# A change to a kernel

A Trainium2 kernel in Tile. Each change is traced through the code before it is run; then its result is given, and at the end why.

## The inputs

From the reference program:

~~~python
D_MODEL = 2048
BATCH = 1
SEQ = 256
DEPTH = 2
GRID_W = 64
POOL_WINDOWS = (2, 4, 8, 16)
POOL_GROUPS = 4
POOL_GROUP_W = D_MODEL // 16
POOL_W = POOL_GROUPS * POOL_GROUP_W
ATT_HEAD_DIM = 128
ATT_HEADS = (D_MODEL - POOL_W) // ATT_HEAD_DIM
ATT_KV_HEADS = 4
ATT_GROUP = ATT_HEADS // ATT_KV_HEADS
Q_W = ATT_HEADS * ATT_HEAD_DIM
KV_W = ATT_KV_HEADS * ATT_HEAD_DIM
Q_BLOCK = 128
ROPE_THETA = 10000.0
AB_IN_W = POOL_W + Q_W + 2 * KV_W
AB_OUT_W = POOL_W + Q_W
MLSTM_HEADS = 8
MLSTM_HEAD_DIM = D_MODEL // MLSTM_HEADS
MLSTM_W = MLSTM_HEADS * MLSTM_HEAD_DIM
MLSTM_CHUNK = 64
C_IN_W = 4 * MLSTM_W + 4 * MLSTM_HEADS
FORGET_BIAS = 3.0
D_FF = 5632
CONV_WIDTH = 3
NORM_EPS = 1e-6
kernel_name = "hybrid_pool_gqa_mlstm_convffn_encoder"
_drawn_inputs = setup_inputs
def setup_inputs(seed: int = 0) -> dict:
    key = jax.random.key(seed)
    ks = jax.random.split(key, 20)
    n_even = (DEPTH + 1) // 2
    n_odd = DEPTH // 2
    f32 = jnp.float32
    def dense(k, shape, fan_in):
        return jax.random.normal(k, shape, f32) * (fan_in ** -0.5)
    def gain(k, shape):
        return 1.0 + 0.02 * jax.random.normal(k, shape, f32)
    x = jax.random.normal(ks[0], (BATCH, SEQ, D_MODEL), f32)
    norm_mix = gain(ks[1], (DEPTH, D_MODEL))
    norm_ffn = gain(ks[2], (DEPTH, D_MODEL))
    w_in_ab = dense(ks[3], (n_even, D_MODEL, AB_IN_W), D_MODEL)
    pool_w = dense(ks[4], (n_even, POOL_GROUPS, POOL_GROUP_W, POOL_GROUP_W), POOL_GROUP_W)
    pool_scale = gain(ks[5], (n_even, POOL_W))
    q_norm = gain(ks[6], (n_even, ATT_HEAD_DIM))
    k_norm = gain(ks[7], (n_even, ATT_HEAD_DIM))
    w_out_ab = dense(ks[8], (n_even, AB_OUT_W, D_MODEL), AB_OUT_W)
    w_in_c = dense(ks[9], (n_odd, D_MODEL, C_IN_W), D_MODEL)
    gate_base = jnp.array([0.0, FORGET_BIAS, 0.0, FORGET_BIAS], f32)[None, :, None]
    b_gate_c = (gate_base + 0.1 * jax.random.normal(ks[10], (n_odd, 4, MLSTM_HEADS), f32)).reshape(
        n_odd, 4 * MLSTM_HEADS
    )
    h_norm_c = gain(ks[11], (n_odd, MLSTM_W))
    w_out_c = dense(ks[12], (n_odd, MLSTM_W, D_MODEL), MLSTM_W)
    w_up = dense(ks[13], (DEPTH, D_MODEL, 2 * D_FF), D_MODEL)
    conv_w = dense(ks[14], (DEPTH, CONV_WIDTH, 2 * D_FF), CONV_WIDTH)
    conv_b = 0.02 * jax.random.normal(ks[15], (DEPTH, 2 * D_FF), f32)
    w_down = dense(ks[16], (DEPTH, D_FF, D_MODEL), D_FF)
    return {
        "x": x,
        "norm_mix": norm_mix,
        "norm_ffn": norm_ffn,
        "w_in_ab": w_in_ab,
        "pool_w": pool_w,
        "pool_scale": pool_scale,
        "q_norm": q_norm,
        "k_norm": k_norm,
        "w_out_ab": w_out_ab,
        "w_in_c": w_in_c,
        "b_gate_c": b_gate_c,
        "h_norm_c": h_norm_c,
        "w_out_c": w_out_c,
        "w_up": w_up,
        "conv_w": conv_w,
        "conv_b": conv_b,
        "w_down": w_down,
    }
def setup_inputs(seed=0):
    import zlib
    import numpy as np
    out = dict(_drawn_inputs(seed))
    spreads = {}
    factors = {'pool_scale': 4.151,
     'q_norm': 8.0,
     'k_norm': 8.0,
     'h_norm_c': 23.05,
     'norm_ffn': 3.138,
     'conv_b': 3.208}
    for name, (base, spread) in spreads.items():
        noise = np.random.default_rng([zlib.crc32(name.encode()), seed]).standard_normal(out[name].shape)
        drawn = base * np.exp(spread * noise) if base else spread * noise
        out[name] = jnp.asarray(drawn.astype(out[name].dtype))
    for name, factor in factors.items():
        out[name] = (out[name] * factor).astype(out[name].dtype)
    return out
~~~

## The kernel

This version passes the check below. Parts that the changes do not touch are left out, as marked.

~~~python
from contextlib import ExitStack
import numpy as np
import concourse.bass as bass
import concourse.tile as tile
from concourse import mybir
from concourse._compat import with_exitstack
F32 = mybir.dt.float32
F32R = mybir.dt.float32r
AF = mybir.ActivationFunctionType
ALU = mybir.AluOpType
AX = mybir.AxisListType
PSUM = bass.MemoryType.PSUM
P = 128
D = 2048
S = 256
KT = D // P
GRID_W = 64
THETA = 10000.0
EPS = 1e-6
HD = 128
HEADS = 12
KVH = 4
GROUP = HEADS // KVH
WINDOWS = (2, 4, 8, 16)
MH = 8
MD = 256
DFF = 5632
FT = DFF // P
FCH = [8, 8, 8, 8, 8, 4]
CH = 8
NEG = -1.0e30
ATT_PARTS = [[4 + h for h in range(8)], [0, 1, 2, 3], [4 + h for h in range(8, 12)]]
ML_PARTS = [list(range(12)), list(range(12, 16))]
C_GAIN = 0
C_ID = 64
C_ONE = C_ID + P
C_CONV = C_ONE + P
C_PSC = C_CONV + 2 * 88 * 4
C_HN = C_PSC + 4
NC_ALL = C_HN + 16
A_QN = 0
A_COS = A_QN + 512
A_PW = A_COS + 512
A_INV = A_PW + 512
NC_ATT = A_INV + 1024
M_MSK = 0
M_BG = M_MSK + 512
NC_ML = M_BG + 32
class Stream:
    def __init__(self, nc, wpool, spool, srcs, load_ahead, split_ahead):
        self.nc, self.wpool, self.spool, self.srcs = nc, wpool, spool, srcs
        self.la, self.sa = load_ahead, split_ahead
        self.w, self.hl = {}, {}
        self.n_load = self.n_split = self.at = 0
    def _load(self):
        i = self.n_load
        w = self.wpool.tile([P, CH * P], F32, tag="w", name=f"w{i}")
        self.nc.sync.dma_start(w, self.srcs[i])
        self.w[i] = w
        self.n_load += 1
    def _split(self):
        i = self.n_split
        w = self.w.pop(i)
        hl = self.spool.tile([P, 2, CH * P], F32R, tag="hl", name=f"hl{i}")
        self.nc.scalar.copy(hl[:, 0, :], w)
        self.nc.vector.tensor_sub(hl[:, 1, :], w, hl[:, 0, :].bitcast(F32))
        self.hl[i] = hl
        self.n_split += 1
    def ahead(self, i):
        n = len(self.srcs)
        while self.n_load < min(n, i + self.la + 1):
            if self.n_load >= self.n_split + self.la - self.sa + 1:
                self._split()
            self._load()
        while self.n_split < min(n, i + self.sa + 1):
            self._split()
    def next(self):
        i = self.at
        self.ahead(i)
        self.at += 1
        return self.hl.pop(i)
@with_exitstack
def trunk(ctx: ExitStack, tc: tile.TileContext, xT, call, catt, cml, wgate, weights, out):
    nc = tc.nc
    v, a, g, pe = nc.vector, nc.scalar, nc.gpsimd, nc.tensor
    def pool(name, bufs, **kw):
        return ctx.enter_context(tc.tile_pool(name=name, bufs=bufs, **kw))
    cp = pool("const", 1)
    xp = pool("xres", 1)
    actp = pool("act", 1)
    wp = pool("wraw", 6)
    sp = pool("wsplit", 4)
    smp = pool("small", 2)
    mmp = pool("mm", 2, space=PSUM)
    psp = pool("ps", 4, space=PSUM)
    cst = cp.tile([P, NC_ALL], F32, tag="call", name="cst")
    a.dma_start(cst[:, :C_CONV], call[:, :C_CONV])
    x = xp.tile([P, KT, S], F32, tag="x", name="x")
    st = Stream(nc, wp, sp, weights, 5, 2)
    for i in range(4):
        nc.sync.dma_start(x[:, 4 * i : 4 * i + 4, :], xT[:, 4 * i : 4 * i + 4, :])
        st.n_load < 3 and st._load()
    a.dma_start(cst[:, C_CONV:], call[:, C_CONV:])
    ident = cst[:, C_ID : C_ID + P]
    ones = cst[:, C_ONE : C_ONE + P]
    def gain(n, k):
        c = C_GAIN + n * KT + k
        return cst[:, c : c + 1]
    def mm(out_, lhsT, rhs, start, stop):
        pe.matmul(out_, lhsT, rhs, start=start, stop=stop, skip_group_check=True)
    def rsqrt(ss, n, scale, name):
        t = smp.tile([P, n], F32, tag=f"rv{n}", name=f"rv_{name}")
        v.tensor_scalar(t, ss, scale, EPS, ALU.mult, ALU.add)
        y = smp.tile([P, n], F32, tag=f"ry{n}", name=f"ry_{name}")
        g.tensor_tensor(y, t, mhalf[:, :n], ALU.pow)
        e = smp.tile([P, n], F32, tag=f"re{n}", name=f"re_{name}")
        v.tensor_mul(e, y, y)
        v.tensor_mul(e, e, t)
        v.tensor_scalar(e, e, -0.5, 1.5, ALU.mult, ALU.add)
        v.tensor_mul(e, e, y)
        return e
    mhalf = cp.tile([P, 8], F32, tag="mhalf", name="mhalf")
    v.memset(mhalf, -0.5)
    class Norm:
        def __init__(self, n):
            self.n = n
            self.xx = actp.tile([P, KT, 2, S], F32R, tag="A", name=f"xx{n}")
            self.acc = smp.tile([P, S], F32, tag="acc", name=f"acc{n}")
            self.done = 0
        def add(self, k, cnt):
            n = self.n
            for j in range(k, k + cnt):
                a.activation(self.xx[:, j, 0, :], x[:, j, :], AF.Copy, scale=gain(n, j))
                v.scalar_tensor_tensor(
                    self.xx[:, j, 1, :], x[:, j, :], gain(n, j),
                    self.xx[:, j, 0, :].bitcast(F32), ALU.mult, ALU.subtract)
                if self.done == 0:
                    a.activation(self.acc, x[:, j, :], AF.Square)
                else:
                    sq = smp.tile([P, S], F32, tag="sq", name=f"sq{n}_{j}")
                    a.activation(sq, x[:, j, :], AF.Square)
                    g.tensor_add(self.acc, self.acc, sq)
                self.done += 1
        def finish(self):
            n = self.n
            pt = psp.tile([P, 512], F32, tag="ps", name=f"nps{n}")
            for t in range(2):
                mm(pt[:, t : t + 1], self.acc[:, t * P : t * P + P], ones[:, 0:1], True, True)
            self.rcol = rsqrt(pt[:, 0:2], 2, 1.0 / D, f"n{n}")
            dg = smp.tile([P, 2, P], F32, tag="sq", name=f"dg{n}")
            for t in range(2):
                v.tensor_scalar_mul(dg[:, t, :], ident, self.rcol[:, t : t + 1])
            pr = psp.tile([P, 512], F32, tag="ps", name=f"npr{n}")
            mm(pr[:, 0:S], ones, dg.rearrange("p a b -> p (a b)"), True, True)
            self.R = smp.tile([P, S], F32, tag="R", name=f"R{n}")
            v.tensor_copy(self.R, pr[:, 0:S])
    def stat_group(act, kts, name):
        ps = mmp.tile([P, 2, 2, S], F32, tag="mm", name=name)
        stat_part(ps, act, kts, True, True)
        return ps
    def stat_part(ps, act, kts, first, last):
        n = len(kts)
        hl = None
        for i, k in enumerate(kts):
            if i % 4 == 0:
                hl = st.next()
            src = act(k)
            for m in range(2):
                c = ((i % 4) * 2 + m) * P
                mm(ps[:, m].rearrange("p a b -> p (a b)"), hl[:, 0, c : c + P],
                   src.rearrange("p a b -> p (a b)"), first and i == 0, False)
                mm(ps[:, m, 1, :], hl[:, 1, c : c + P], src[:, 0, :], False, last and i == n - 1)
    def mov_group(act, name):
        ps = mmp.tile([P, 2, 512], F32, tag="mm", name=name)
        hl = None
        for k in range(KT):
            if k % 2 == 0:
                hl = st.next()
            src = act(k)
            c = (k % 2) * 512
            for t in range(2):
                xh, xl = src[:, 0, t * P : t * P + P], src[:, 1, t * P : t * P + P]
                mm(ps[:, t, :], xh, hl[:, 0, c : c + 512], k == 0, False)
                mm(ps[:, t, :], xh, hl[:, 1, c : c + 512], False, False)
                mm(ps[:, t, :], xl, hl[:, 0, c : c + 512], False, k == KT - 1)
        return ps
    def gather(tp, ps, name):
        tb = tp.tile([P, 2, S], F32, tag="tb", name=f"tb_{name}")
        a.copy(tb, ps[:, :, 1, :])
        v.tensor_add(tb, ps[:, :, 0, :], tb)
        return tb
    def bc(ap, n):
        return ap.unsqueeze(1).to_broadcast([ap.shape[0], n, ap.shape[1]])
    def out_proj(cat, norm, tp, name, parts):
        pss = [mmp.tile([P, 2, 2, S], F32, tag="mm", name=f"op{name}_{i}") for i in range(2)]
        for i, kts in enumerate(parts):
            for ps in pss:
                stat_part(ps, cat, kts, i == 0, i == len(parts) - 1)
        for d2 in range(KT // 2):
            ps = pss[d2] if d2 < 2 else stat_group(cat, sum(parts, []), f"op{name}_{d2}")
            u = gather(tp, ps, f"op{name}_{d2}")
            xs = x[:, 2 * d2 : 2 * d2 + 2, :]
            g.tensor_add(xs, xs, u)
            norm.add(2 * d2, 2)
    def attention_layer(norm, nxt):
        with ExitStack() as es:
            def lp(name, bufs):
                return es.enter_context(tc.tile_pool(name=name, bufs=bufs, reuse_waits="tile"))
            kp, tp, t1p = lp("att_c", 1), lp("att_t", 2), lp("att_1", 1)
            kc = tp.tile([P, A_PW], F32, tag="rot", name="katt")
            a.dma_start(kc, catt[:, :A_PW])
            catb = [actp.tile([P, 8, 2, S], F32R, tag=f"B{i}", name=f"cat{i}") for i in range(2)]
            def cat(k):
                return catb[k // 8][:, k % 8]
            tab = kp.tile([P, 4, 2, P], F32, tag="tab", name="tab")
            for i in range(4):
                gn = kc[:, A_QN + i * P : A_QN + (i + 1) * P]
                tr = kc[:, A_COS + (i % 2) * 2 * P : A_COS + (i % 2 + 1) * 2 * P]
                g.tensor_mul(tab[:, i], tr.rearrange("p (t d) -> p t d", t=2), bc(gn, 2))
            def block(ps, ti, dst, name):
                rot = tp.tile([P, 2, 512], F32, tag="rot", name=f"rot_{name}")
                for t in range(2):
                    q0 = tp.tile([P, 512], F32, tag="q0", name=f"q0_{name}{t}")
                    a.activation(q0, ps[:, t, :], AF.Copy, scale=norm.rcol[:, t : t + 1])
                    sq = t1p.tile([P, 512], F32, tag="qsq", name=f"qsq_{name}{t}")
                    g.tensor_mul(sq, q0, q0)
                    ss = smp.tile([P, 4], F32, tag="qss", name=f"qss_{name}{t}")
                    v.tensor_reduce(ss, sq.rearrange("p (h d) -> p h d", h=4), AX.X, ALU.add)
                    rq = rsqrt(ss, 4, 1.0 / HD, f"q{name}{t}")
                    t2 = t1p.tile([P, 512], F32, tag="qt2", name=f"qt2_{name}{t}")
                    q4 = q0.rearrange("p (h a b c) -> p h a b c", h=4, a=2, b=2)
                    o4 = t2.rearrange("p (h a b c) -> p h a b c", h=4, a=2, b=2)
                    gs = tab[:, ti + 1, t].rearrange("p (a b c) -> p a b c", a=2, b=2)
                    for b in range(2):
                        gb = gs[:, :, b, :].unsqueeze(1).to_broadcast([P, 4, 2, 32])
                        v.tensor_mul(o4[:, :, :, b, :], q4[:, :, :, 1 - b, :], gb)
                    r = rot[:, t, :]
                    g.tensor_mul(r.rearrange("p (h d) -> p h d", h=4),
                                 q0.rearrange("p (h d) -> p h d", h=4), bc(tab[:, ti, t], 4))
                    g.tensor_add(r, r, t2)
                    r4 = r.rearrange("p (h d) -> p h d", h=4)
                    v.tensor_mul(r4, r4, rq.unsqueeze(2).to_broadcast([P, 4, P]))
                for h2 in range(2):
                    tr = psp.tile([P, 2, S], F32, tag="ps", name=f"tr_{name}{h2}")
                    for h in range(2):
                        for t in range(2):
                            c = (2 * h2 + h) * P
                            pe.transpose(tr[:, h, t * P : t * P + P], rot[:, t, c : c + P], ident)
                    d = dst(h2)
                    a.copy(d[:, 0], tr)
                    v.tensor_sub(d[:, 1], tr, d[:, 0].bitcast(F32))
            def head(h, qt, hh, kt, vt):
                kv = h // GROUP
                sc = psp.tile([P, 2, S], F32, tag="ps", name=f"sc{h}")
                for t in range(2):
                    q_h = qt[:, 0, hh, t * P : t * P + P]
                    q_l = qt[:, 1, hh, t * P : t * P + P]
                    mm(sc[:, t, :], q_h, kt[:, 0, kv, :], t == 0, False)
                    mm(sc[:, t, :], q_h, kt[:, 1, kv, :], False, False)
                    mm(sc[:, t, :], q_l, kt[:, 0, kv, :], False, t == 1)
                scale = HD ** -0.5
                mx = smp.tile([P, 2], F32, tag="mx", name=f"mx{h}")
                v.tensor_reduce(mx, sc, AX.X, ALU.max)
                v.tensor_scalar_mul(mx, mx, -scale)
                pr = tp.tile([P, 2, S], F32, tag="pr", name=f"pr{h}")
                sm = smp.tile([P, 2], F32, tag="sm", name=f"sm{h}")
                for t in range(2):
                    a.activation(pr[:, t, :], sc[:, t, :], AF.Exp, bias=mx[:, t : t + 1], scale=scale,
                                 accum_out=sm[:, t : t + 1])
                v.reciprocal(sm, sm)
                for t in range(2):
                    v.tensor_scalar_mul(pr[:, t, :], pr[:, t, :], sm[:, t : t + 1])
                tr = psp.tile([P, 2, S], F32, tag="ps", name=f"ptr{h}")
                for s_ in range(2):
                    for t in range(2):
                        pe.transpose(tr[:, s_, t * P : t * P + P], pr[:, t, s_ * P : s_ * P + P], ident)
                pt = tp.tile([P, 2, 2, S], F32R, tag="pt", name=f"pt{h}")
                a.copy(pt[:, 0], tr)
                v.tensor_sub(pt[:, 1], tr, pt[:, 0].bitcast(F32))
                ov = psp.tile([P, 2, S], F32, tag="ps", name=f"ov{h}")
                for s_ in range(2):
                    v_h = vt[:, 0, s_, kv * P : kv * P + P]
                    v_l = vt[:, 1, s_, kv * P : kv * P + P]
                    mm(ov[:, 0, :], v_h, pt[:, 0, s_, :], s_ == 0, False)
                    mm(ov[:, 0, :], v_h, pt[:, 1, s_, :], False, False)
                    mm(ov[:, 0, :], v_l, pt[:, 0, s_, :], False, s_ == 1)
                c = cat(4 + h)
                a.copy(c[:, 0, :], ov[:, 0, :])
                v.tensor_sub(c[:, 1, :], ov[:, 0, :], c[:, 0, :].bitcast(F32))
            def xx(k):
                return norm.xx[:, k]
            ps = mov_group(xx, "kproj")
            norm.finish()
            kt = kp.tile([P, 2, 4, S], F32R, tag="kt", name="kt")
            block(ps, 2, lambda h2: kt[:, :, 2 * h2 : 2 * h2 + 2, :], "k")
            vt = kp.tile([P, 2, 2, 512], F32R, tag="vt", name="vt")
            for qb in range(3):
                ps = mov_group(xx, f"qproj{qb}")
                qt = [tp.tile([P, 2, 2, S], F32R, tag="qt", name=f"qt{qb}{i}") for i in range(2)]
                block(ps, 0, lambda h2: qt[h2], f"q{qb}")
                if qb == 0:
                    ps = mov_group(xx, "vproj")
                    vf = tp.tile([P, 2, 512], F32, tag="rot", name="vf")
                    for t in range(2):
                        a.activation(vf[:, t, :], ps[:, t, :], AF.Copy, scale=norm.rcol[:, t : t + 1])
                    a.copy(vt[:, 0], vf)
                    v.tensor_sub(vt[:, 1], vf, vt[:, 0].bitcast(F32))
                for hh in range(4):
                    head(qb * 4 + hh, qt[hh // 2], hh % 2, kt, vt)
            pw = tp.tile([P, 4, P], F32, tag="rot", name="pw")
            a.dma_start(pw.rearrange("p g d -> p (g d)"), catt[:, A_PW : A_PW + 512])
            inv = tp.tile([P, 4, S], F32, tag="rot", name="inv")
            a.dma_start(inv.rearrange("p g d -> p (g d)"), catt[:, A_INV:])
            for g2 in range(2):
                ps = stat_group(xx, list(range(KT)), f"pool{g2}")
                u = gather(tp, ps, f"pool{g2}")
                v.tensor_mul(u, u, bc(norm.R, 2))
                py = psp.tile([P, 2, S], F32, tag="ps", name=f"py{g2}")
                for j in range(2):
                    gi = 2 * g2 + j
                    w = WINDOWS[gi]
                    pad = tp.tile([P, S + 16], F32, tag="q0", name=f"pad{gi}")
                    v.memset(pad, 0.0)
                    v.tensor_copy(pad[:, 8 : 8 + S], u[:, j, :])
                    n, ln = 1, S + 16
                    cur = pad
                    while n < w:
                        nx = t1p.tile([P, S + 16], F32, tag=("qsq", "qt2")[n.bit_length() % 2], name=f"w{gi}_{n}")
                        ln -= n
                        v.tensor_add(nx[:, :ln], cur[:, :ln], cur[:, n : n + ln])
                        cur, n = nx, 2 * n
                    o = 8 - w // 2
                    ms = tp.tile([P, S], F32, tag="pr", name=f"ms{gi}")
                    v.tensor_mul(ms, cur[:, o : o + S], inv[:, gi])
                    v.tensor_sub(ms, ms, u[:, j, :])
                    mm(py[:, j, :], pw[:, gi, :], ms, True, True)
                    ys = tp.tile([P, S], F32, tag="pr", name=f"ys{gi}")
                    a.activation(ys, py[:, j, :], AF.Copy, scale=cst[:, C_PSC + gi : C_PSC + gi + 1])
                    c = cat(gi)
                    a.copy(c[:, 0, :], ys)
                    v.tensor_sub(c[:, 1, :], ys, c[:, 0, :].bitcast(F32))
            out_proj(cat, nxt, tp, "0", ATT_PARTS)
    def mlstm_layer(norm, nxt):
        with ExitStack() as es:
            def lp(name, bufs):
                return es.enter_context(tc.tile_pool(name=name, bufs=bufs, reuse_waits="tile"))
            kp, tp, t1p = lp("ml_c", 1), lp("ml_t", 2), lp("ml_1", 1)
            kc = kp.tile([P, NC_ML], F32, tag="kc", name="kml")
            a.dma_start(kc, cml)
            wgf = t1p.tile([P, KT, 32], F32, tag="vf", name="wgf")
            a.dma_start(wgf, wgate)
            wg = t1p.tile([P, KT, 2, 32], F32R, tag="at", name="wg")
            a.copy(wg[:, :, 0, :], wgf)
            v.tensor_sub(wg[:, :, 1, :], wgf, wg[:, :, 0, :].bitcast(F32))
            identr = kp.tile([P, P], F32R, tag="identr", name="identr")
            a.copy(identr, ident)
            catb = [actp.tile([P, 8, 2, S], F32R, tag=f"B{i}", name=f"mcat{i}") for i in range(2)]
            def cat(k):
                return catb[k // 8][:, k % 8]
            def xx(k):
                return norm.xx[:, k]
            def gates():
                ps = psp.tile([P, 2, 2, 32], F32, tag="ps", name="gps")
# ... lines 364 to 371 left out
                gb = kp.tile([P, 2, 32], F32, tag="gb", name="gb")
                a.copy(gb, ps[:, :, 1, :])
                v.tensor_add(gb, ps[:, :, 0, :], gb)
                gp = kp.tile([P, 2, 2, 40], F32, tag="gp", name="gp")
# ... lines 376 to 384 left out
                rows = psp.tile([P, 2, S], F32, tag="ps", name="rows")
# ... lines 386 to 390 left out
                Q = slice(0, 40)
                ra = t1p.tile([40, 4, S], F32, tag="vf", name="rows_a")
                rb = t1p.tile([40, 4, S], F32, tag="at", name="rows_b")
# ... lines 394 to 409 left out
                gr = kp.tile([40, 2, S], F32R, tag="gr", name="gr")
                a.copy(gr[:, 0], gg)
                v.tensor_sub(gr[:, 1], gg, gr[:, 0].bitcast(F32))
                cols = psp.tile([P, 2, 2, 40], F32, tag="ps", name="cols")
# ... lines 414 to 418 left out
                mc = kp.tile([P, 2, 8, 2, 2], F32, tag="mc", name="mc")
# ... lines 420 to 424 left out
            def scaled(ps, name, scale, hl):
                u = gather(tp, ps, name)
                v.scalar_tensor_tensor(u, u, scale, bc(norm.R, 2), ALU.mult, ALU.mult)
                if not hl:
                    return u
                r = tp.tile([P, 2, 2, S], F32R, tag=name[0] + "hl", name=f"hl_{name}")
                a.copy(r[:, 0], u)
                v.tensor_sub(r[:, 1], u, r[:, 0].bitcast(F32))
                return r
# ... lines 434 to 439 left out
            def scores(h, q, kk, gr, mc):
                G = psp.tile([P, 2, S], F32, tag="ps", name=f"G{h}")
# ... lines 442 to 446 left out
                arg = t1p.tile([P, 6 * P], F32, tag="arg", name=f"arg{h}")
# ... lines 448 to 451 left out
                qk = psp.tile([P, 2, S], F32, tag="ps", name=f"qk{h}")
# ... lines 453 to 458 left out
                den = smp.tile([P, 4], F32, tag="den", name=f"den{h}")
# ... lines 460 to 462 left out
                r = smp.tile([P, 4], F32, tag="denr", name=f"denr{h}")
# ... lines 464 to 466 left out
                A = t1p.tile([P, 2, S], F32, tag="Amat", name=f"A{h}")
# ... lines 468 to 472 left out
                tr = psp.tile([P, 2, S], F32, tag="ps", name=f"atr{h}")
# ... lines 474 to 476 left out
                at = t1p.tile([P, 2, 2, S], F32R, tag="at", name=f"at{h}")
# ... lines 478 to 480 left out
            def values(h, at, vt, hh):
                av = psp.tile([P, 2, MD], F32, tag="ps", name=f"av{h}")
# ... lines 483 to 489 left out
                ss = smp.tile([P, 2], F32, tag="hss", name=f"hss{h}")
                hn = t1p.tile([P, 2, MD], F32, tag="hn", name=f"hn{h}")
# ... lines 492 to 494 left out
                for t in range(2):
                    a.activation(hn[:, t, :], av[:, t, :], AF.Copy, scale=r[:, t : t + 1])
                return hn
            def gated(h, hn, og):
                tr = psp.tile([P, 2, S], F32, tag="ps", name=f"htr{h}")
                for e in range(2):
                    for t in range(2):
                        pe.transpose(tr[:, e, t * P : t * P + P], hn[:, t, e * P : e * P + P], ident)
                y = t1p.tile([P, 2, S], F32, tag="y", name=f"y{h}")
                for e in range(2):
                    c = C_HN + 2 * h + e
                    v.scalar_tensor_tensor(y[:, e, :], tr[:, e, :], cst[:, c : c + 1], og[:, e, :],
                                           ALU.mult, ALU.mult)
                dst = catb[h // 4][:, (2 * h) % 8 : (2 * h) % 8 + 2]
                a.copy(dst[:, :, 0, :], y)
                v.tensor_sub(dst[:, :, 1, :], y, dst[:, :, 0, :].bitcast(F32))
            gr = mc = None
            for hp in range(MH // 2):
                ps = mov_group(xx, f"mv{hp}")
                if hp == 0:
                    norm.finish()
                vf = t1p.tile([P, 2, 512], F32, tag="vf", name=f"mvf{hp}")
                for t in range(2):
                    a.activation(vf[:, t, :], ps[:, t, :], AF.Copy, scale=norm.rcol[:, t : t + 1])
                vt = t1p.tile([P, 2, 2, 512], F32R, tag="vt", name=f"mvt{hp}")
                a.copy(vt[:, 0], vf)
                v.tensor_sub(vt[:, 1], vf, vt[:, 0].bitcast(F32))
                if hp == 0:
                    gr, mc = gates()
                for hh in range(2):
                    h = 2 * hp + hh
                    q = scaled(stat_group(xx, list(range(KT)), f"mq{h}"), f"q{h}", MD ** -0.5, True)
                    kk = scaled(stat_group(xx, list(range(KT)), f"mk{h}"), f"k{h}", 1.0, True)
                    at = scores(h, q, kk, gr, mc)
                    hn = values(h, at, vt, hh)
                    o = scaled(stat_group(xx, list(range(KT)), f"mo{h}"), f"o{h}", 1.0, False)
                    og = t1p.tile([P, 2, S], F32, tag="og", name=f"og{h}")
                    a.activation(og, o, AF.Exp, scale=-1.0)
                    g.tensor_scalar_add(og, og, 1.0)
                    v.reciprocal(og, og)
                    gated(h, hn, og)
            out_proj(cat, nxt, tp, "1", ML_PARTS)
    def ffn_layer(layer, norm, nxt):
        with ExitStack() as es:
            def lp(name, bufs):
                return es.enter_context(tc.tile_pool(name=name, bufs=bufs, reuse_waits="tile"))
            tp = lp(f"ff{layer}", 2)
            def cw(tl, j):
                c = C_CONV + layer * 88 * 4 + tl * 4 + j
                return cst[:, c : c + 1]
            def xx(k):
                return norm.xx[:, k]
            def up(f, gt, i):
                ps = stat_group(xx, list(range(KT)), f"up{layer}_{f}")
                if f == 0:
                    norm.finish()
                u = gather(tp, ps, f"up{layer}_{f}")
                g.tensor_mul(u, u, bc(norm.R, 2))
                y = tp.tile([P, 2, S], F32, tag="y", name=f"y{layer}_{f}")
                for j in range(2):
                    tl = f + j * FT
                    a.activation(y[:, j, :], u[:, j, :], AF.Identity, scale=cw(tl, 1), bias=cw(tl, 3))
                    v.scalar_tensor_tensor(y[:, j, 1:S], u[:, j, 0 : S - 1], cw(tl, 0), y[:, j, 1:S],
                                           ALU.mult, ALU.add)
                    v.scalar_tensor_tensor(y[:, j, 0 : S - 1], u[:, j, 1:S], cw(tl, 2), y[:, j, 0 : S - 1],
                                           ALU.mult, ALU.add)
                s_ = tp.tile([P, S], F32, tag="silu", name=f"s{layer}_{f}")
                a.activation(s_, y[:, 0, :], AF.Silu)
                v.tensor_mul(s_, s_, y[:, 1, :])
                a.copy(gt[:, i, 0, :], s_)
                v.tensor_sub(gt[:, i, 1, :], s_, gt[:, i, 0, :].bitcast(F32))
            def down_evac(u, d0, last):
                xs = x[:, d0 : d0 + 2, :]
                if last and nxt is None:
                    v.tensor_add(xs, xs, u)
                    nc.sync.dma_start(out[:, d0 : d0 + 2, :], xs)
                    return
                g.tensor_add(xs, xs, u)
                if last:
                    nxt.add(d0, 2)
            def down(c, gt, last):
                for d2 in range(KT // 2):
                    ps = stat_group(lambda k: gt[:, k], list(range(FCH[c])), f"dn{layer}_{c}_{d2}")
                    down_evac(gather(tp, ps, f"dn{layer}_{c}_{d2}"), 2 * d2, last)
            f, gts = 0, []
            for c, n in enumerate(FCH):
                gt = actp.tile([P, 8, 2, S], F32R, tag=f"B{c % 2}", name=f"g{layer}_{c}")
                gts.append(gt)
                for i in range(n):
                    up(f, gt, i)
                    f += 1
                if c:
                    down(c - 1, gts[c - 1], False)
            down(len(FCH) - 1, gts[-1], True)
# ... lines 589 to 597 left out
def _stat(w, kts):
    k = len(kts)
    t = w.reshape(k, P, 2, P)[:, :, :, :]
    return t.reshape(k // 4, 4, P, 2, P).transpose(0, 2, 1, 3, 4).reshape(k // 4, P, CH * P)
def _mov(w):
    return w.reshape(KT // 2, 2, P, 512).transpose(0, 2, 1, 3).reshape(KT // 2, P, CH * P)
def _out_chunks(w, parts):
    t = w.reshape(KT, P, D)
    def some(kts, c):
        return _stat(t[kts][:, :, c : c + 256].reshape(len(kts) * P, 256), kts)
    out = [some(kts, c) for kts in parts for c in (0, 256)]
    return np.concatenate(out + [some(sum(parts, []), c) for c in range(512, D, 256)])
def _att_chunks(w_in, w_out):
    pool_w, q_w = 512, HEADS * HD
    cols = [pool_w + q_w, pool_w, pool_w + q_w + 512, pool_w + 512, pool_w + 1024]
    a = [_mov(w_in[:, c : c + 512]) for c in cols]
    a += [_stat(w_in[:, c : c + 256], range(KT)) for c in (0, 256)]
    return np.concatenate(a), _out_chunks(w_out, ATT_PARTS)
def _ml_chunks(w_in, w_out):
    a = []
    for hp in range(MH // 2):
        a.append(_mov(w_in[:, 2 * D + hp * 512 : 2 * D + hp * 512 + 512]))
        for h in (2 * hp, 2 * hp + 1):
            for part in (0, 1, 3):
                c = part * D + h * MD
                a.append(_stat(w_in[:, c : c + 256], range(KT)))
    return np.concatenate(a), _out_chunks(w_out, ML_PARTS)
def _up_chunks(w):
    t = w.reshape(KT // 4, 4, P, 2, FT, P)
    return np.ascontiguousarray(t.transpose(4, 0, 2, 1, 3, 5)).reshape(FT * (KT // 4), P, CH * P)
def _down_chunks(w):
    out, k0 = [], 0
    for n in FCH:
        rows = w[k0 * P : (k0 + n) * P]
        out += [_stat(rows[:, c : c + 256], range(n)) for c in range(0, D, 256)]
        k0 += n
    return np.concatenate(out)
def _ffn_order():
    seq, u, d = [], 0, 0
    for c, n in enumerate(FCH):
        seq += [("u", u + i) for i in range(4 * n)]
        u += 4 * n
        if c:
            m = FCH[c - 1] // 4 * 8
            seq += [("d", d + i) for i in range(m)]
            d += m
    m = FCH[-1] // 4 * 8
    seq += [("d", d + i) for i in range(m)]
    return seq
def _constants():
    rows = S // GRID_W
    row = np.repeat(np.arange(rows), GRID_W).astype(np.float32)
    col = np.tile(np.arange(GRID_W), rows).astype(np.float32)
    half = HD // 2
    inv = (1.0 / (np.float32(THETA) ** (np.arange(0, half, 2, dtype=np.float32) / np.float32(half)))).astype(np.float32)
# ... lines 653 to 655 left out
    sign = np.tile(np.repeat(np.array([-1.0, 1.0], np.float32), 32), 2)
# ... lines 657 to 668 left out
def kernel(**inputs):
# ... lines 670 to 674 left out
    def per_part(vec):
        return vec.reshape(-1, P).T
# ... lines 677 to 680 left out
        parts = [per_part(i["conv_w"][l, j]) for j in range(3)] + [per_part(i["conv_b"][l])]
        conv.append(np.stack(parts, axis=2).reshape(P, 88 * 4))
# ... lines 683 to 686 left out
    def rolled(vec):
        return vec.reshape(2, 2, 32)[:, ::-1].reshape(HD)
    def rep(vec):
        return np.broadcast_to(vec.reshape(1, -1), (P, vec.size))
    qn, kn = i["q_norm"][0], i["k_norm"][0]
    catt = np.concatenate(
        [rep(qn), rep(rolled(qn)), rep(kn), rep(rolled(kn)), cs,
         i["pool_w"][0].transpose(1, 0, 2).reshape(P, 512), invc], axis=1)
# ... lines 695 to 709 left out
    t = {k: nc.dram_tensor(f"in_{k}", val.shape, F32, kind="ExternalInput").ap() for k, val in arrays.items()}
    o = nc.dram_tensor("out", (P, KT, S), F32, kind="ExternalOutput").ap()
    def chunks(name):
        return [t[name][j] for j in range(arrays[name].shape[0])]
    def ffn(l):
        u, d = chunks(f"up{l}"), chunks(f"dn{l}")
        return [(u if w == "u" else d)[j] for w, j in _ffn_order()]
# ... lines 717 to 723 left out
~~~

## The check

Each version is built for the chip and then run in the instruction-level simulator with its race detector on. The run must end, and the outputs must be finite and agree with the reference within bounds. A version can fail by a data race, a semaphore race, a deadlock, NaN or inf, wrong values, a read of memory that it has not written, or a refusal by the build. The simulator fills memory that was never written with NaN and refuses most reads of bytes that still belong to an earlier tile. Tile gives a tile its slot at its first write; tiles of one tag take their slots in the order in which the code first writes them, while other ready work may be reordered; a deadlock over slots is found when the kernel is built.

## Change 1, to the kernel above

~~~diff
--- before.py
+++ after.py
@@ -79,6 +79,29 @@
         self.ahead(i)
         self.at += 1
         return self.hl.pop(i)
+class Weave:
+    def __init__(self):
+        self.t, self.q = 0.0, []
+    def add(self, gen, delay=0.0):
+        e = [self.t + delay, gen]
+        self.q.append(e)
+        return e
+    def _run(self, e):
+        try:
+            e[0] = self.t + next(e[1])
+        except StopIteration:
+            self.q.remove(e)
+    def tick(self, dt):
+        self.t += dt
+        for e in self.q:
+            if e[0] <= self.t:
+                self._run(e)
+                break
+    def until(self, done):
+        while self.q and not done():
+            e = min(self.q, key=lambda e: e[0])
+            self.t = max(self.t, e[0])
+            self._run(e)
 @with_exitstack
 def trunk(ctx: ExitStack, tc: tile.TileContext, xT, call, catt, cml, wgate, weights, out):
     nc = tc.nc
@@ -91,6 +114,7 @@
     wp = pool("wraw", 6)
     sp = pool("wsplit", 4)
     smp = pool("small", 2)
+    sm1 = pool("small1", 1)
     mmp = pool("mm", 2, space=PSUM)
     psp = pool("ps", 4, space=PSUM)
     cst = cp.tile([P, NC_ALL], F32, tag="call", name="cst")
@@ -101,6 +125,7 @@
         nc.sync.dma_start(x[:, 4 * i : 4 * i + 4, :], xT[:, 4 * i : 4 * i + 4, :])
         st.n_load < 3 and st._load()
     a.dma_start(cst[:, C_CONV:], call[:, C_CONV:])
+    wv = Weave()
     ident = cst[:, C_ID : C_ID + P]
     ones = cst[:, C_ONE : C_ONE + P]
     def gain(n, k):
@@ -125,7 +150,7 @@
         def __init__(self, n):
             self.n = n
             self.xx = actp.tile([P, KT, 2, S], F32R, tag="A", name=f"xx{n}")
-            self.acc = smp.tile([P, S], F32, tag="acc", name=f"acc{n}")
+            self.acc = sm1.tile([P, S], F32, tag="acc", name=f"acc{n}")
             self.done = 0
         def add(self, k, cnt):
             n = self.n
@@ -147,13 +172,18 @@
             for t in range(2):
                 mm(pt[:, t : t + 1], self.acc[:, t * P : t * P + P], ones[:, 0:1], True, True)
             self.rcol = rsqrt(pt[:, 0:2], 2, 1.0 / D, f"n{n}")
+            yield 2.5
             dg = smp.tile([P, 2, P], F32, tag="sq", name=f"dg{n}")
             for t in range(2):
                 v.tensor_scalar_mul(dg[:, t, :], ident, self.rcol[:, t : t + 1])
+            yield 1.0
             pr = psp.tile([P, 512], F32, tag="ps", name=f"npr{n}")
             mm(pr[:, 0:S], ones, dg.rearrange("p a b -> p (a b)"), True, True)
-            self.R = smp.tile([P, S], F32, tag="R", name=f"R{n}")
+            self.R = sm1.tile([P, S], F32, tag="R", name=f"R{n}")
             v.tensor_copy(self.R, pr[:, 0:S])
+        def finish_now(self):
+            for _ in self.finish():
+                pass
     def stat_group(act, kts, name):
         ps = mmp.tile([P, 2, 2, S], F32, tag="mm", name=name)
         stat_part(ps, act, kts, True, True)
@@ -170,6 +200,7 @@
                 mm(ps[:, m].rearrange("p a b -> p (a b)"), hl[:, 0, c : c + P],
                    src.rearrange("p a b -> p (a b)"), first and i == 0, False)
                 mm(ps[:, m, 1, :], hl[:, 1, c : c + P], src[:, 0, :], False, last and i == n - 1)
+            wv.tick(0.645)
     def mov_group(act, name):
         ps = mmp.tile([P, 2, 512], F32, tag="mm", name=name)
         hl = None
@@ -183,6 +214,7 @@
                 mm(ps[:, t, :], xh, hl[:, 0, c : c + 512], k == 0, False)
                 mm(ps[:, t, :], xh, hl[:, 1, c : c + 512], False, False)
                 mm(ps[:, t, :], xl, hl[:, 0, c : c + 512], False, k == KT - 1)
+            wv.tick(1.29)
         return ps
     def gather(tp, ps, name):
         tb = tp.tile([P, 2, S], F32, tag="tb", name=f"tb_{name}")
@@ -191,9 +223,10 @@
         return tb
     def bc(ap, n):
         return ap.unsqueeze(1).to_broadcast([ap.shape[0], n, ap.shape[1]])
-    def out_proj(cat, norm, tp, name, parts):
+    def out_proj(cat, norm, tp, name, parts, ready):
         pss = [mmp.tile([P, 2, 2, S], F32, tag="mm", name=f"op{name}_{i}") for i in range(2)]
         for i, kts in enumerate(parts):
+            ready(i)
             for ps in pss:
                 stat_part(ps, cat, kts, i == 0, i == len(parts) - 1)
         for d2 in range(KT // 2):
@@ -219,27 +252,35 @@
                 g.tensor_mul(tab[:, i], tr.rearrange("p (t d) -> p t d", t=2), bc(gn, 2))
             def block(ps, ti, dst, name):
                 rot = tp.tile([P, 2, 512], F32, tag="rot", name=f"rot_{name}")
+                ss = smp.tile([P, 8], F32, tag="qss", name=f"qss_{name}")
+                sqs = []
                 for t in range(2):
                     q0 = tp.tile([P, 512], F32, tag="q0", name=f"q0_{name}{t}")
                     a.activation(q0, ps[:, t, :], AF.Copy, scale=norm.rcol[:, t : t + 1])
-                    sq = t1p.tile([P, 512], F32, tag="qsq", name=f"qsq_{name}{t}")
-                    g.tensor_mul(sq, q0, q0)
-                    ss = smp.tile([P, 4], F32, tag="qss", name=f"qss_{name}{t}")
-                    v.tensor_reduce(ss, sq.rearrange("p (h d) -> p h d", h=4), AX.X, ALU.add)
-                    rq = rsqrt(ss, 4, 1.0 / HD, f"q{name}{t}")
-                    t2 = t1p.tile([P, 512], F32, tag="qt2", name=f"qt2_{name}{t}")
+                    for h in range(4):
+                        sq = t1p.tile([P, S + 16], F32, tag="w", name=f"qsq_{name}{t}{h}")
+                        a.activation(sq[:, :P], ps[:, t, h * P : h * P + P], AF.Square,
+                                     scale=norm.rcol[:, t : t + 1], accum_out=ss[:, 4 * t + h : 4 * t + h + 1])
+                    r = rot[:, t, :]
+                    g.tensor_mul(r.rearrange("p (h d) -> p h d", h=4),
+                                 q0.rearrange("p (h d) -> p h d", h=4), bc(tab[:, ti, t], 4))
                     q4 = q0.rearrange("p (h a b c) -> p h a b c", h=4, a=2, b=2)
+                    t2 = t1p.tile([P, 512], F32, tag=f"qt2{t}", name=f"qt2_{name}{t}")
                     o4 = t2.rearrange("p (h a b c) -> p h a b c", h=4, a=2, b=2)
                     gs = tab[:, ti + 1, t].rearrange("p (a b c) -> p a b c", a=2, b=2)
                     for b in range(2):
                         gb = gs[:, :, b, :].unsqueeze(1).to_broadcast([P, 4, 2, 32])
                         v.tensor_mul(o4[:, :, :, b, :], q4[:, :, :, 1 - b, :], gb)
-                    r = rot[:, t, :]
-                    g.tensor_mul(r.rearrange("p (h d) -> p h d", h=4),
-                                 q0.rearrange("p (h d) -> p h d", h=4), bc(tab[:, ti, t], 4))
-                    g.tensor_add(r, r, t2)
-                    r4 = r.rearrange("p (h d) -> p h d", h=4)
-                    v.tensor_mul(r4, r4, rq.unsqueeze(2).to_broadcast([P, 4, P]))
+                    sqs.append(t2)
+                yield 2.5
+                rq = rsqrt(ss, 8, 1.0 / HD, f"q{name}")
+                for t in range(2):
+                    g.tensor_add(rot[:, t, :], rot[:, t, :], sqs[t])
+                yield 5.0
+                for t in range(2):
+                    r4 = rot[:, t, :].rearrange("p (h d) -> p h d", h=4)
+                    v.tensor_mul(r4, r4, rq[:, 4 * t : 4 * t + 4].unsqueeze(2).to_broadcast([P, 4, P]))
+                yield 2.5
                 for h2 in range(2):
                     tr = psp.tile([P, 2, S], F32, tag="ps", name=f"tr_{name}{h2}")
                     for h in range(2):
@@ -249,6 +290,7 @@
                     d = dst(h2)
                     a.copy(d[:, 0], tr)
                     v.tensor_sub(d[:, 1], tr, d[:, 0].bitcast(F32))
+                    yield 1.0
             def head(h, qt, hh, kt, vt):
                 kv = h // GROUP
                 sc = psp.tile([P, 2, S], F32, tag="ps", name=f"sc{h}")
@@ -269,7 +311,8 @@
                                  accum_out=sm[:, t : t + 1])
                 v.reciprocal(sm, sm)
                 for t in range(2):
-                    v.tensor_scalar_mul(pr[:, t, :], pr[:, t, :], sm[:, t : t + 1])
+                    a.activation(pr[:, t, :], pr[:, t, :], AF.Copy, scale=sm[:, t : t + 1])
+                yield 5.0
                 tr = psp.tile([P, 2, S], F32, tag="ps", name=f"ptr{h}")
                 for s_ in range(2):
                     for t in range(2):
@@ -277,6 +320,9 @@
                 pt = tp.tile([P, 2, 2, S], F32R, tag="pt", name=f"pt{h}")
                 a.copy(pt[:, 0], tr)
                 v.tensor_sub(pt[:, 1], tr, pt[:, 0].bitcast(F32))
+                yield 3.5
+                while "v" not in done:
+                    yield 1.0
                 ov = psp.tile([P, 2, S], F32, tag="ps", name=f"ov{h}")
                 for s_ in range(2):
                     v_h = vt[:, 0, s_, kv * P : kv * P + P]
@@ -287,59 +333,84 @@
                 c = cat(4 + h)
                 a.copy(c[:, 0, :], ov[:, 0, :])
                 v.tensor_sub(c[:, 1, :], ov[:, 0, :], c[:, 0, :].bitcast(F32))
+                done.add(h)
             def xx(k):
                 return norm.xx[:, k]
-            ps = mov_group(xx, "kproj")
-            norm.finish()
+            done = set()
             kt = kp.tile([P, 2, 4, S], F32R, tag="kt", name="kt")
-            block(ps, 2, lambda h2: kt[:, :, 2 * h2 : 2 * h2 + 2, :], "k")
             vt = kp.tile([P, 2, 2, 512], F32R, tag="vt", name="vt")
-            for qb in range(3):
-                ps = mov_group(xx, f"qproj{qb}")
+            def k_block(ps):
+                fin = norm.finish()
+                yield next(fin)
+                yield from block(ps, 2, lambda h2: kt[:, :, 2 * h2 : 2 * h2 + 2, :], "k")
+                yield from fin
+            def q_block(ps, qb, gap):
                 qt = [tp.tile([P, 2, 2, S], F32R, tag="qt", name=f"qt{qb}{i}") for i in range(2)]
-                block(ps, 0, lambda h2: qt[h2], f"q{qb}")
-                if qb == 0:
-                    ps = mov_group(xx, "vproj")
-                    vf = tp.tile([P, 2, 512], F32, tag="rot", name="vf")
-                    for t in range(2):
-                        a.activation(vf[:, t, :], ps[:, t, :], AF.Copy, scale=norm.rcol[:, t : t + 1])
-                    a.copy(vt[:, 0], vf)
-                    v.tensor_sub(vt[:, 1], vf, vt[:, 0].bitcast(F32))
+                yield from block(ps, 0, lambda h2: qt[h2], f"q{qb}")
                 for hh in range(4):
-                    head(qb * 4 + hh, qt[hh // 2], hh % 2, kt, vt)
-            pw = tp.tile([P, 4, P], F32, tag="rot", name="pw")
-            a.dma_start(pw.rearrange("p g d -> p (g d)"), catt[:, A_PW : A_PW + 512])
-            inv = tp.tile([P, 4, S], F32, tag="rot", name="inv")
-            a.dma_start(inv.rearrange("p g d -> p (g d)"), catt[:, A_INV:])
-            for g2 in range(2):
-                ps = stat_group(xx, list(range(KT)), f"pool{g2}")
+                    wv.add(head(qb * 4 + hh, qt[hh // 2], hh % 2, kt, vt), gap * hh)
+            def pool_group(ps, g2):
+                if g2 == 0:
+                    pw = tp.tile([P, 4, P], F32, tag="rot", name="pw")
+                    a.dma_start(pw.rearrange("p g d -> p (g d)"), catt[:, A_PW : A_PW + 512])
+                    inv = tp.tile([P, 4, S], F32, tag="rot", name="inv")
+                    a.dma_start(inv.rearrange("p g d -> p (g d)"), catt[:, A_INV:])
+                    pool_c.extend((pw, inv))
+                pw, inv = pool_c
                 u = gather(tp, ps, f"pool{g2}")
                 v.tensor_mul(u, u, bc(norm.R, 2))
+                yield 0.6
+                mss = []
+                for j in range(2):
+                    gi = 2 * g2 + j
+                    w = WINDOWS[gi]
+                    eng = (v, g)[gi == 2]
+                    pad = tp.tile([P, S + 16], F32, tag="q0", name=f"pad{gi}")
+                    g.memset(pad, 0.0)
+                    g.tensor_copy(pad[:, 8 : 8 + S], u[:, j, :])
+                    n, ln = 1, S + 16
+                    cur = pad
+                    while n < w:
+                        nx = t1p.tile([P, S + 16], F32, tag=("w", f"qt2{j}")[n.bit_length() % 2],
+                                      name=f"w{gi}_{n}")
+                        ln -= n
+                        eng.tensor_add(nx[:, :ln], cur[:, :ln], cur[:, n : n + ln])
+                        cur, n = nx, 2 * n
+                    o = 8 - w // 2
+                    ms = tp.tile([P, S], F32, tag="pr", name=f"ms{gi}")
+                    eng.tensor_mul(ms, cur[:, o : o + S], inv[:, gi])
+                    eng.tensor_sub(ms, ms, u[:, j, :])
+                    mss.append(ms)
+                    yield 1.0
+                yield 3.0
                 py = psp.tile([P, 2, S], F32, tag="ps", name=f"py{g2}")
                 for j in range(2):
                     gi = 2 * g2 + j
-                    w = WINDOWS[gi]
-                    pad = tp.tile([P, S + 16], F32, tag="q0", name=f"pad{gi}")
-                    v.memset(pad, 0.0)
-                    v.tensor_copy(pad[:, 8 : 8 + S], u[:, j, :])
-                    n, ln = 1, S + 16
-                    cur = pad
-                    while n < w:
-                        nx = t1p.tile([P, S + 16], F32, tag=("qsq", "qt2")[n.bit_length() % 2], name=f"w{gi}_{n}")
-                        ln -= n
-                        v.tensor_add(nx[:, :ln], cur[:, :ln], cur[:, n : n + ln])
-                        cur, n = nx, 2 * n
-                    o = 8 - w // 2
-                    ms = tp.tile([P, S], F32, tag="pr", name=f"ms{gi}")
-                    v.tensor_mul(ms, cur[:, o : o + S], inv[:, gi])
-                    v.tensor_sub(ms, ms, u[:, j, :])
-                    mm(py[:, j, :], pw[:, gi, :], ms, True, True)
+                    mm(py[:, j, :], pw[:, gi, :], mss[j], True, True)
                     ys = tp.tile([P, S], F32, tag="pr", name=f"ys{gi}")
                     a.activation(ys, py[:, j, :], AF.Copy, scale=cst[:, C_PSC + gi : C_PSC + gi + 1])
                     c = cat(gi)
                     a.copy(c[:, 0, :], ys)
                     v.tensor_sub(c[:, 1, :], ys, c[:, 0, :].bitcast(F32))
-            out_proj(cat, nxt, tp, "0", ATT_PARTS)
+                done.add(f"pool{g2}")
+            wv.add(k_block(mov_group(xx, "kproj")), 1.0)
+            wv.add(q_block(mov_group(xx, "qproj0"), 0, 5.5))
+            ps = mov_group(xx, "vproj")
+            vf = tp.tile([P, 2, 512], F32, tag="rot", name="vf")
+            for t in range(2):
+                a.activation(vf[:, t, :], ps[:, t, :], AF.Copy, scale=norm.rcol[:, t : t + 1])
+            a.copy(vt[:, 0], vf)
+            v.tensor_sub(vt[:, 1], vf, vt[:, 0].bitcast(F32))
+            done.add("v")
+            for qb in (1, 2):
+                wv.add(q_block(mov_group(xx, f"qproj{qb}"), qb, (5.5, 4.5)[qb - 1]))
+            pool_c = []
+            for g2 in range(2):
+                wv.add(pool_group(stat_group(xx, list(range(KT)), f"pool{g2}"), g2))
+            need = [set(range(8)), {"pool0", "pool1"}, set(range(8, 12))]
+            def ready(i):
+                wv.until(lambda: need[i] <= done)
+            out_proj(cat, nxt, tp, "0", ATT_PARTS, ready)
     def mlstm_layer(norm, nxt):
         with ExitStack() as es:
             def lp(name, bufs):
@@ -512,7 +583,7 @@
             for hp in range(MH // 2):
                 ps = mov_group(xx, f"mv{hp}")
                 if hp == 0:
-                    norm.finish()
+                    norm.finish_now()
                 vf = t1p.tile([P, 2, 512], F32, tag="vf", name=f"mvf{hp}")
                 for t in range(2):
                     a.activation(vf[:, t, :], ps[:, t, :], AF.Copy, scale=norm.rcol[:, t : t + 1])
@@ -533,7 +604,7 @@
                     g.tensor_scalar_add(og, og, 1.0)
                     v.reciprocal(og, og)
                     gated(h, hn, og)
-            out_proj(cat, nxt, tp, "1", ML_PARTS)
+            out_proj(cat, nxt, tp, "1", ML_PARTS, lambda i: None)
     def ffn_layer(layer, norm, nxt):
         with ExitStack() as es:
             def lp(name, bufs):
@@ -547,7 +618,7 @@
             def up(f, gt, i):
                 ps = stat_group(xx, list(range(KT)), f"up{layer}_{f}")
                 if f == 0:
-                    norm.finish()
+                    norm.finish_now()
                 u = gather(tp, ps, f"up{layer}_{f}")
                 g.tensor_mul(u, u, bc(norm.R, 2))
                 y = tp.tile([P, 2, S], F32, tag="y", name=f"y{layer}_{f}")
~~~

### Trace

1. Hunks in order.
   - `Weave`: a trace-time queue of generators.
   - `sm1` pool, bufs 1: now holds `acc` and `R`.
   - `finish` becomes a generator with `finish_now`.
   - `wv.tick(0.645)` per k in `stat_part`, `wv.tick(1.29)` per k in `mov_group`.
   - `out_proj` gains `ready(i)`.
   - `block`: ACT squares with `accum_out` into `ss` [P,8]; tags `w`, `qt20`, `qt21`; yields.
   - `head`: ACT normalisation, yields, a wait for `"v"`.
   - Attention body: `k_block`, `q_block`, `pool_group` (`eng` is g for gi 2), `done`, `need`.
   - mLSTM and FFN call `finish_now`.

2. Does every `finish` still execute? A bare call would now do nothing. mLSTM and FFN use `finish_now`. Attention uses `fin = norm.finish()`, then `yield next(fin)`, then `yield from fin`, which resumes after the first yield and writes `R`. Closed, apart from the omitted lines 589 to 597.

3. Single slots for `acc` and `R`. `acc1` is first written in `out_proj`'s `norm.add`; `acc0` was last read by the matmuls of `finish`, earlier in the code. `R{n+1}` is written after the last `bc(norm.R, 2)` of the layer before. No later reader of the old tile exists.

4. Clock by hand. kproj ends at 20.64; `k_block` is due at 21.64. In qproj0: 21.93 writes `rcol`; 24.51 reads the kproj PSUM; 27.09 runs rsqrt; 32.25 multiplies; 34.83 and 36.12 transpose; 37.41 makes `dg`; 38.70 writes `R`. qproj0 ends at 41.28, so `rcol`, `kt` and `R` exist before any q block, vproj or pool reads them.

5. q block 0 runs from 42.57 to 55.47 inside vproj; head 0 starts at 56.76 and transposes at 61.92, the last vproj tick. Could `ov` read an unwritten `vt`? `while "v" not in done` holds it back; `vt` is written in line before `done.add("v")`, and head 0's `ov` comes at 65.79. Closed.

6. The `mm` tag (2 slots): kproj is read at 24.51 before vproj needs its slot; qproj0 at 42.57, before qproj1; vproj directly after its group; qproj1 at 85.14, before pool0; qproj2 at 105.135, before pool1. `op0_1` needs pool1's slot: at `ready(0)`, `until` takes the smallest due time, pool1 at 123.84, whose gather reads it, then head 7 at 124.115. Good.

7. `block` operands: `accum_out` fills columns `4*t+h`, all eight, before `rsqrt(ss, 8, ...)`; `mhalf` is [P, 8]. `sq` has no reader and is reused on ACT in order. Arithmetic is that of the old code: sum of (ps·rcol)², the rotary sum, then times `rq`. `t2` now lives across a yield, in separate tags per t. The `AF.Copy` with an AP scale in `head` works in place over identical elements.

8. The `rot` tag (2 slots): katt, rot_k, rot_q0, vf, rot_q1, rot_q2, pw, inv. pool0 starts at 114.165, yet rot_q2 is transposed only at 116.10 and 117.39. So inv's DMA is coded before the reads that free its slot. Is it a cycle? Those transposes need `tr` slots in `ps` and the multiply already traced at 113.52. Their evacuation writes qt tiles whose former readers are scores of heads 4 to 7; head 7's scores are traced at 115.455. None of this reads inv or a pool result. With other ready work reordered, the transposes go first and inv follows.

9. The `pr` tag (2 slots) is the sharper case. Ticks give pr6, pr7 (115.455), ms0 (116.745), ms1 (118.035), pr8 (121.26), ys0 and ys1 (123.195), pr9 (123.84).
   - ms0 takes pr6's slot, whose transposes are at 114.81.
   - ms1 needs pr7's transposes, coded at 120.615. Those need only a `ps` slot.
   - pr8 needs ms0 free, that is py0's j=0 matmul. sc8 holds one `ps` slot meanwhile and py0 takes another of four.
   - ys0 needs pr8's slot or ms1's.

10. Can ys0 close a ring? `py` is one 2 KiB bank, and Tile serialises two engines on a bank, so the j=1 matmul that frees ms1 waits for ys0's activation. That way round is shut. The other slot is pr8's, freed by head 8's transposes into ptr8. `ps` order is ptr7, sc8, py0, sc9, ov7, ptr8. sc8 goes once pr8's exponentials are done, ptr7 once pt7 is made, and ov7 after its cat writes. py0 and sc9 stay held, leaving two slots for ov7 and ptr8. ptr8 runs, pr8 is freed, ys0 runs, the j=1 matmul frees ms1, ys1 follows and py0 is released. No ring.

11. Second pass, in out_proj part 0: ms2 (124.76), ms3 (126.05), ptr8 (126.695), pr10 (128.63), ptr9 (129.275), ov8 (130.565), py1 with ys2 and ys3 (131.21), ov9 (133.145), ptr10 (133.79), pr11 (134.435). ms2 and ms3 need pr9 freed by ptr9, while sc10 holds one `ps` slot. pr10 takes ms2's slot after py1's j=0 matmul. ys2 takes pr10's after ptr10, whose `ps` predecessors ov8 and ov9 depend on pt8 and pt9 only. `pt` has at most two alive, and pt10 follows ov8. This also resolves.

12. Pool tags. gi 2: n=1 in `qt20`, n=2 in `w`, n=4 in `qt20`, each written after its old tile's reader in the code. gi 3: `qt21`, `w`, `qt21`, `w`. The `w` tile of gi 1 waits on ms1's multiply, settled in step 9. All g operands are SBUF, and gi 2 uses g for adds, multiply and subtract. The `pad` memset precedes the copy on g over the same partitions, and Tile tracks that dependence.

13. Completeness. `need` matches ATT_PARTS: k 4 to 11 are heads 0 to 7, then pool 0 to 3, then heads 8 to 11. `until` drains heads 8 to 11 before part 2, so the queue is empty before the pools close. `pool_c` exists before any `pool_group` body runs. Weight order (kproj, qproj0, vproj, qproj1, qproj2, pools) is unchanged, and no generator calls `st.next()`.

14. Space: t1p grows by about 1 KiB (`w` 1088 B, two 2 KiB tiles, against 4 KiB), while `acc` and `R` give back 2 KiB. PSUM tags are unchanged.

15. Weighing: no wrong bytes or unwritten reads appear. The riskiest new access is ys0's first write in tag `pr`, behind pr8 and ms1; it is closed by head 8's `pe.transpose` of `pr`, which depends on nothing in the pool group after py0's j=0 matmul. The remaining doubt is a slot deadlock, should the builder reorder less freely than assumed. The forecast is a pass.

Verdict before the run: it passes the check (chance of passing: 77 in 100).

### Result

The version passed the check.

## Why change 1 passed

A near version deadlocked:

~~~text
DeadlockException: Deadlock detected!
Tile rot_q2_1296 (needed by I-1308, InstTensorTensor from kernel.py::265) is waiting for a slot of tag 'rot' of pool 'att_t' (bufs=2); all of that tag's slots are held by inv_1249, pw_1247.
Tile pad0_1516 (needed by I-1517, InstMemset from kernel.py::362) is waiting for a slot of tag 'q0' of pool 'att_t' (bufs=2); all of that tag's slots are held by q0_q20_1298, q0_q21_1312.
Tile hl54_1871 (needed by I-1872, InstTensorCopy from kernel.py::65) is waiting for a slot of tag 'hl' of pool 'wsplit' (bufs=4); all of that tag's slots are held by hl49_1610, hl51_1729, hl52_1775, hl53_1816.
[cut]
~~~

From that version to this one:

~~~diff
--- before.py
+++ after.py
@@ -351,4 +351,11 @@
                     wv.add(head(qb * 4 + hh, qt[hh // 2], hh % 2, kt, vt), gap * hh)
             def pool_group(ps, g2):
+                if g2 == 0:
+                    pw = tp.tile([P, 4, P], F32, tag="rot", name="pw")
+                    a.dma_start(pw.rearrange("p g d -> p (g d)"), catt[:, A_PW : A_PW + 512])
+                    inv = tp.tile([P, 4, S], F32, tag="rot", name="inv")
+                    a.dma_start(inv.rearrange("p g d -> p (g d)"), catt[:, A_INV:])
+                    pool_c.extend((pw, inv))
+                pw, inv = pool_c
                 u = gather(tp, ps, f"pool{g2}")
                 v.tensor_mul(u, u, bc(norm.R, 2))
@@ -398,8 +405,5 @@
             for qb in (1, 2):
                 wv.add(q_block(mov_group(xx, f"qproj{qb}"), qb, (5.5, 4.5)[qb - 1]))
-            pw = tp.tile([P, 4, P], F32, tag="rot", name="pw")
-            a.dma_start(pw.rearrange("p g d -> p (g d)"), catt[:, A_PW : A_PW + 512])
-            inv = tp.tile([P, 4, S], F32, tag="rot", name="inv")
-            a.dma_start(inv.rearrange("p g d -> p (g d)"), catt[:, A_INV:])
+            pool_c = []
             for g2 in range(2):
                 wv.add(pool_group(stat_group(xx, list(range(KT)), f"pool{g2}"), g2))
~~~

The fragile place is tag `rot`, two slots, where `pw` and `inv` share with `rot_q2`. Tile serves one tag in the order of first writes (stated under the check); what decides is which tile is first written earlier.

In the near version `pw` and `inv` are loaded straight after `wv.add(q_block(...))` for qb 2, before any tick runs that generator. The message shows the result: `rot_q2_1296` waits, both slots held by `inv_1249, pw_1247`. Those are released only after both pool groups' reads. But `pad0_1516` waits for `q0`, held by `q0_q20_1298, q0_q21_1312`, whose readers include the multiply into `rot_q2` (I-1308, line 265, its first write, `g.tensor_mul(r...)`). That closes the ring. The `hl54_1871` wait is likely a consequence: the stalled block and pool work holds up the out-projection matmuls that read the earlier `hl` tiles.

Here the loads sit in `pool_group` under `if g2 == 0:`. That body first runs at 114.165, while `q_block` for qb 2 first writes `rot_q2` at 105.135. So `inv` waits on `rot_q2`, not the reverse, and the transposes that free it need no pool result. In the starting kernel `pw` followed the whole qb loop, so all block code preceded it. The near version's deadlock gives no program, so nothing reaches a chip.

The trace in hindsight. One detail is false: step 11 says `ms2` needs `pr9` freed, but in tag `pr` the order is ys0, ys1, pr9, ms2, ms3, so `ms2` can take the slot of `ys0` or `ys1` that `pr9` leaves, and of the two only `ms3` can have to wait for `pr9`. The forecast does not turn on it. Step 8 decided it: it places `rot_q2` before `pw` and `inv` and follows what frees `inv`'s slot. Recounting the ticks gives the same times (105.135, 113.52, 114.165, 116.10, 117.39). It never looked at tag `q0`, where the pads queue behind `q0_q20` and `q0_q21`, the other half of the near version's ring; step 15 named tag `pr` as the riskiest instead. Steps 10 and 11 rest on two premises: that ready work is reordered, which the check allows, and that a new tile may take whichever slot comes free, which the message supports, since `hl53_1816` has a slot while the older `hl49_1610` still holds its own and `hl50` does not. The pass shows there is no slot cycle in this build; it does not show that those reasons are the builder's. Step 2 sets aside left-out lines.

To carry over. When generators defer tile code in Tile, list for each shared tag the first writes in the order the tracing runs them, and check that long-lived tiles which together hold all of that tag's slots are not first written ahead of one that their own release depends on, through other tags too.
